# A change to a kernel

A Trainium2 kernel in raw Bass. Each change is traced through the code before it is run; then its result is given, and at the end why.

## The inputs

From the reference program:

~~~python
D_MODEL = 2048
BATCH = 1
SEQ = 256
DEPTH = 1
DEC_BATCH = 8
DEC_SEQ = 1
PAST_LEN = 2048
PAGE_SIZE = 128
HEAD_DIM = 128
MIX_WIDTH = D_MODEL
NSA_WIDTH = MIX_WIDTH // 2
GDN_WIDTH = MIX_WIDTH - NSA_WIDTH
NSA_HEADS = NSA_WIDTH // HEAD_DIM
NSA_KV_HEADS = max(1, NSA_HEADS // 4)
NSA_GROUP = NSA_HEADS // NSA_KV_HEADS
KV_WIDTH = NSA_KV_HEADS * HEAD_DIM
CMP_BLOCK = 32
SEL_BLOCK = 64
CMP_PER_SEL = SEL_BLOCK // CMP_BLOCK
SEL_TOPN = 16
WINDOW = 512
NSA_Q_BLOCK = 64
CMP_HIDDEN = HEAD_DIM
GDN_HEADS = GDN_WIDTH // HEAD_DIM
CONV_WIDTH = 4
GDN_CHUNK = 64
PEER_HEADS = 8
PEER_NKEYS = 128
PEER_N_EXPERTS = PEER_NKEYS * PEER_NKEYS
PEER_QDIM = 256
PEER_TOPK = 16
PEER_BLOCK = 128
NORM_EPS = 1e-6
NEG_INF = -1e30
FORCE_SCORE = 1e4
IN_SPLITS = (NSA_WIDTH, 2 * KV_WIDTH, 2 * KV_WIDTH, 2 * KV_WIDTH, 3 * NSA_HEADS,
             3 * GDN_WIDTH, GDN_WIDTH, GDN_HEADS, GDN_HEADS)
IN_COLS = sum(IN_SPLITS)
kernel_name = 'hybrid_nsa_gdn_peer_adaln_step'
~~~

The reference program's inputs, by name, type and shape:

~~~text
x_prompt: float32 [1, 256, 2048]
x_sample: float32 [8, 1, 2048]
cache_cmp_kv: float32 [1, 160, 128, 2, 2, 128]
cache_sel_kv: float32 [1, 160, 128, 2, 2, 128]
state_win_kv: float32 [1, 8, 512, 2, 2, 128]
state_conv: float32 [1, 8, 3, 3072]
state_gdn: float32 [1, 8, 8, 128, 128]
page_table: int32 [8, 16]
c_prompt: float32 [1, 2048]
c_sample: float32 [8, 2048]
w_ada: float32 [1, 2048, 12288]
b_ada: float32 [1, 12288]
norm_mix: float32 [1, 2048]
norm_ffn: float32 [1, 2048]
w_in: float32 [1, 2048, 6696]
cmp_pe: float32 [1, 2, 32, 128]
cmp_w1: float32 [1, 2, 32, 128, 128]
cmp_b1: float32 [1, 2, 128]
cmp_w2: float32 [1, 2, 128, 128]
conv_w: float32 [1, 4, 3072]
gdn_a_log: float32 [1, 8]
gdn_dt_bias: float32 [1, 8]
gdn_norm: float32 [1, 128]
w_out: float32 [1, 2048, 2048]
peer_wq: float32 [1, 2048, 2048]
peer_keys: float32 [1, 2, 128, 128]
peer_u: float32 [1, 16384, 2048]
peer_v: float32 [1, 16384, 2048]
final_norm: float32 [2048]
~~~

## The kernel

This version passes the check below. Parts that the changes do not touch are left out, as marked.

~~~python
from contextlib import ExitStack
import numpy as np
import concourse.bass as bass
from concourse import mybir
from concourse.alu_op_type import AluOpType as ALU
F32 = mybir.dt.float32
I32 = mybir.dt.int32
U32 = mybir.dt.uint32
ACT = mybir.ActivationFunctionType
AX = mybir.AxisListType.X
P = 128
D = 2048
KD = D // P
T = 256
NT = T // P
NB = 8
TC = T + NB
HD = 128
HEADS = 8
KVH = 2
# ... lines 21 to 26 left out
CMP = 32
# ... lines 28 to 37 left out
SCALE = float(HD) ** -0.5
B_Q, B_CK, B_CV, B_SK, B_SV, B_WK, B_WV, B_GQ, B_GK, B_GV, B_Z, NBLK = 0, 8, 10, 12, 14, 16, 18, 20, 28, 36, 44, 52
# ... lines 40 to 79 left out
def layer_program(nc, io, outs):
    ctx = ExitStack()
    with ctx:
        sb = lambda name, shape, dt=F32: ctx.enter_context(nc.sbuf_tensor("sb_" + name, shape, dt))
        made = {}
        def sem(name):
            if name not in made:
                old_names, names = (FRONT, MIXING) if name in MIXING else (DELTA, EXPERTS)
                n = names.index(name) if name in names else len(old_names)
                made[name] = sem(old_names[n]) if n < len(old_names) else ctx.enter_context(nc.semaphore(name))
            return made[name]
# ... lines 91 to 94 left out
        work = sb("work", [P, 7168])
# ... lines 96 to 98 left out
        ident = sb("ident", [P, P])
        ones = sb("ones", [P, P])
# ... lines 101 to 111 left out
        ps = ctx.enter_context(nc.psum_tensor("ps", [P, 8, 512], F32))
        v3 = lambda t, off, a, b: t[:, off:off + a * b].rearrange("p (a b) -> p a b", b=b)
        v4 = lambda t, off, a, b, c: t[:, off:off + a * b * c].rearrange("p (a b c) -> p a b c", b=b, c=c)
        xT3, hT3, pT3 = v3(xT, 0, KD, TC), v3(hT, 0, KD, TC), v3(pT, 0, NBLK, TC)
# ... lines 116 to 122 left out
        peT = params[:, 2 * P + 51:2 * P + 115]
# ... lines 124 to 143 left out
        n_static = {}
        def step(eng, s, ins, by=1):
            ins.then_inc(s, by)
            n_static[s] = n_static.get(s, 0) + by
            eng.wait_ge(s, n_static[s])
        def mark(s, ins, by=1):
            ins.then_inc(s, by)
            n_static[s] = n_static.get(s, 0) + by
            return n_static[s]
# ... lines 153 to 159 left out
        def bank(i):
            return ps[:, i, :]
# ... lines 162 to 253 left out
        def pe_x(pe, t):
            row, rows, got = ((xrow, P, "x_in"), (xrow2, P, "x2_in"), (xrow_s, NB, "xs_in"))[t]
# ... lines 256 to 278 left out
        def dve_setup(dve):
# ... lines 280 to 284 left out
            c = sem("first_steps")
# ... lines 286 to 293 left out
        def dve_x(dve, t):
            rows = (P, P, NB)[t]
            for k4 in range(KD // 4):
                n = 4 * t + k4
                dve.wait_ge(sem("x_blocks"), n + 1)
                dve.tensor_copy(xT3[:, 4 * k4:4 * k4 + 4, t * P:t * P + rows],
                                bank(n % 2).rearrange("p (k c) -> p k c", k=4)[:, :, 0:rows]).then_inc(sem("x_moved"), 1)
# ... lines 301 to 316 left out
        def act_norm(act, n, squares, x_ready, m_shift, bk=0):
# ... lines 318 to 321 left out
            act.activation(rstd, bank(bk)[:, 0:TC], ACT.Sqrt, bias=eps_col, scale=1.0 / D).then_inc(sem("root"), 1)
            for k in range(KD):
                act.wait_ge(sem("h_scaled"), KD * (n - 1) + k + 1)
                act.activation(hT3[:, k, 0:T], hT3[:, k, 0:T], ACT.Identity, bias=mod3[:, m_shift + k, 0:1]).then_inc(sem("h_prompt"), 1)
        def pe_norm(pe, n, q, squares, bk=0):
# ... lines 327 to 331 left out
        def dve_norm(dve, n, normT, m_shift, m_scale):
# ... lines 333 to 339 left out
            dve.tensor_tensor(hT3[:, :, T:TC], hT3[:, :, T:TC], mod3[:, m_shift:m_shift + KD, 1:9], ALU.add).then_inc(sem("h_sample"), 1)
# ... lines 341 to 415 left out
        def dve_in(dve):
# ... lines 417 to 421 left out
            for m in range(IN_ITEMS):
                for half in range(2):
                    dve.wait_ge(sem("proj_sum"), 8 + 2 * m + half + 1)
                    dve.tensor_scalar(pT3[:, B_GQ + 2 * m + half, :], bank(half)[:, 0:TC], 1.0, None, ALU.mult).then_inc(sem("proj_moved"), 1)
# ... lines 426 to 447 left out
        eG = cols("eG", 16)
        eGl = cols("eGl", 16)
        eGd = cols("eGd", 16)
        gt3, beta3, gl3 = v3(gt, 0, 3, 40), v3(beta, 0, 3, 8), v3(gl, 0, 3, 8)
        B2 = lambda ap, n: ap.unsqueeze(2).to_broadcast([ap.shape[0], ap.shape[1], n])
        B1 = lambda ap, n: ap.unsqueeze(1).to_broadcast([ap.shape[0], n, ap.shape[1]])
        state_slot = [(G_NEXT + 2 + i) % RING for i in range(2)]
        R = [v3(work, 1024 * i, HEADS, P) for i in range(7)]
        KR, VR, SG, AM, QK, PM, QM = R
# ... lines 457 to 483 left out
        def dve_conv(dve):
            c = sem("first_steps")
# ... lines 486 to 497 left out
            mark(sem("csum_ready"), dve.tensor_copy(stT[:, 0, 0:1], csum[:, 0, 0:1]))
            for b in range(24):
# ... lines 500 to 507 left out
                dve.scalar_tensor_tensor(t[:, 3:T], x[:, 0:T - 3], w(0), t[:, 3:T], ALU.mult, ALU.add).then_inc(sem("conv_sum"), 1)
        def act_conv(act):
            silu = [0]
            def conv_silu():
                b = silu[0]
                if b < 24:
                    act.wait_ge(sem("conv_sum"), b + 1)
                    act.activation(qkv3[:, b, 0:T], ctmp[b % 4], ACT.Silu).then_inc(sem("conv_silu"), 1)
                    silu[0] += 1
            for n in range(20):
                act.wait_ge(sem("proj_sum"), 8 + 32 + n + 1)
                act.activation(pT3[:, n, :], bank(n % 2)[:, 0:TC], ACT.Copy).then_inc(sem("proj_moved"), 1)
                if n == 3:
                    act.wait_ge(sem("csum_ready"), 1)
                    act.activation(qkv3[:, :, T:TC], csum, ACT.Silu).then_inc(sem("csilu"), 1)
# ... lines 523 to 527 left out
            act.activation(pT3[:, B_Z:NBLK, :], pT3[:, B_Z:NBLK, :], ACT.Silu).then_inc(sem("z_ready"), 1)
        rootw = work[:, 4096:4096 + TC]
        root16 = rootw[0:16]
        def act_delta_gates(act):
# ... lines 532 to 539 left out
            act.activation(beta3, gt3[:, :, 24:32], ACT.Sigmoid).then_inc(sem("beta_ready"), 1)
            act.activation(v3(gates, 0, 3, 24), gt3[:, :, 0:24], ACT.Sigmoid).then_inc(sem("gates_ready"), 1)
            act.wait_ge(sem("sp_abs"), 1)
            act.activation(spb, spb, ACT.Exp, scale=-1.0).then_inc(sem("act_steps"), 1)
            act.activation(decay_in[:, 0:8], decay_in[:, 0:8], ACT.Exp).then_inc(sem("act_steps"), 1)
            act.wait_ge(sem("act_steps"), 2)
            act.activation(spb, spb, ACT.Ln, bias=ones[:, 0:1]).then_inc(sem("softplus"), 1)
# ... lines 547 to 558 left out
        def dve_delta_gates(dve):
            c = sem("first_steps")
# ... lines 561 to 569 left out
            for b in range(16):
                dve.wait_ge(sem("qk_spread"), b + 1)
                inverse = bank(1 + b % 4)[:, 0:TC]
                if b < 8:
                    dve.scalar_tensor_tensor(qkv3[:, b, :], qkv3[:, b, :], SCALE, inverse, ALU.mult, ALU.mult).then_inc(sem("qk_ready"), 1)
# ... lines 575 to 582 left out
            dve.tensor_tensor(eGd, spa[:, 0:16], bank(4)[:, 0:16], ALU.subtract).then_inc(sem("decay_left"), 1)
        def pe_delta_gates(pe):
            pe.wait_ge(sem("log_decay"), 1)
            pe.matmul(bank(4)[:, 0:16], upto[:], gl[:, 0:16], start=True, stop=True)
            pe.matmul(bank(4)[:, 16:32], ones[:], gl[:, 0:16], start=True, stop=True).then_inc(sem("decay_sums"), 1)
        def act_decay(act):
            act.wait_ge(sem("decay_left"), 1)
            act.activation(eG, bank(4)[:, 0:16], ACT.Exp).then_inc(sem("decay_exps"), 1)
            act.activation(eGl, bank(4)[:, 16:32], ACT.Exp).then_inc(sem("decay_exps"), 1)
            act.activation(eGd, eGd, ACT.Exp).then_inc(sem("decay_exps"), 1)
        col = lambda j: slice(j * P, (j + 1) * P)
        HALF = lambda u: slice(4 * u, 4 * u + 4)
        pair = lambda i: ps[:, i:i + 2, :].rearrange("p a (b c) -> p (a b) c", c=P)
        hb = lambda i, h: ps[:, i + h // 4, (h % 4) * P:(h % 4 + 1) * P]
        def pe_chunk(pe, j):
            n = lambda per, k=0: per * j + k
            pe.wait_ge(sem("sg_ready"), n(1, 1))
            if j:
                pe.wait_ge(sem("state_new"), 1)
                pe.wait_ge(sem("delta_out"), 1)
            for u in range(2):
                mm = pe.matmul(bank(u), upto[:], SG[:, HALF(u), :], start=True, stop=True)
            mm.then_inc(sem("decay_mm"), 1)
            for h in range(HEADS):
                mm = pe.matmul(hb(2, h), SG[:, h, :], upto[:], start=True, stop=True)
# ... lines 608 to 623 left out
            for h in range(HEADS):
                mm = pe.transpose(hb(2, h), qkv3[:, 8 + h, col(j)], ident[:])
            mm.then_inc(sem("rows_T"), 1)
            pe.wait_ge(sem("decay_moved"), n(3, 3))
            for h in range(HEADS):
                mm = pe.transpose(hb(4, h), qkv3[:, 16 + h, col(j)], ident[:])
# ... lines 630 to 632 left out
            for h in range(HEADS):
                mm = pe.transpose(hb(6, h), QM[:, h, :], ident[:])
            mm.then_inc(sem("p0_T"), 1)
            for l in range(1, 7):
                for u in range(2):
# ... lines 638 to 644 left out
                    for h in range(4 * u, 4 * u + 4):
                        mm = pe.matmul(hb(0, h), SG[:, h, :], PM[:, h, :], start=True, stop=True)
                    mm.then_inc(sem("y_mm"), 1)
                for u in range(2):
                    i = 2 * (6 * j + l - 1) + u
                    pe.wait_ge(sem("y_moved"), i + 1)
                    if l == 1:
                        pe.wait_ge(sem("rows_moved"), n(2, 2))
# ... lines 653 to 656 left out
                    mm.then_inc(sem("py_mm"), 1)
# ... lines 658 to 667 left out
            for u in range(2):
                pe.wait_ge(sem("r_ready"), n(2, u + 1))
                for h in range(4 * u, 4 * u + 4):
                    mm = pe.matmul(hb(6, h), PM[:, h, :], VR[:, h, :], start=True, stop=True)
                mm.then_inc(sem("vn_mm"), 1)
            pe.wait_ge(sem("qg_ready"), n(1, 1))
            pe.wait_ge(sem("kd_ready"), n(1, 1))
# ... lines 675 to 683 left out
            mm.then_inc(sem("s_mm"), 1)
        def act_chunk(act, j):
            n = lambda per, k=0: per * j + k
            if j:
                act.wait_ge(sem("vn_used"), 1)
            for i, dst in enumerate((AM, QK, YV)):
                act.wait_ge(sem("decay_mm"), n(3, i + 1))
                if i == 2:
                    act.wait_ge(sem("qk_ready"), 16)
                act.activation(dst, pair(2 * i), ACT.Exp).then_inc(sem("decay_moved"), 1)
            for i, dst in enumerate((KR, VR)):
                act.wait_ge(sem("rows_T"), n(2, i + 1))
                act.activation(dst, pair(2 + 2 * i), ACT.Copy).then_inc(sem("rows_moved"), 1)
            act.wait_ge(sem("p0_T"), n(1, 1))
            act.activation(PM, pair(6), ACT.Copy).then_inc(sem("p0_ready"), 1)
            act.wait_ge(sem("q_scaled"), n(1, 1))
            for l in range(1, 7):
                for u in range(2):
                    i = 2 * (6 * j + l - 1) + u
                    act.wait_ge(sem("y_mm"), i + 1)
                    if l > 1:
                        act.wait_ge(sem("yq_mm"), 2 * (5 * j + l - 2) + u + 1)
                    act.activation(YV[:, HALF(u), :], v3(bank(u), 0, 4, P), ACT.Copy).then_inc(sem("y_moved"), 1)
            act.wait_ge(sem("py_mm"), 12 * (j + 1))
            for u in range(2):
                act.wait_ge(sem("vn_mm"), n(2, u + 1))
                act.activation(YV[:, HALF(u), :], v3(bank(6 + u), 0, 4, P), ACT.Copy).then_inc(sem("vn_moved"), 1)
        def dve_chunk(dve, j):
            n = lambda per, k=0: per * j + k
            c = sem("first_steps")
# ... lines 714 to 717 left out
            dve.tensor_tensor(SG, B1(above[:], HEADS), B2(gl3[:, j, :], P), ALU.mult).then_inc(sem("sg_ready"), 1)
            dve.wait_ge(sem("decay_moved"), n(3, 1))
            step(dve, c, dve.tensor_tensor(AM, AM, B1(above[:], HEADS), ALU.mult))
            step(dve, c, dve.tensor_tensor(AM, AM, B2(beta3[:, j, :], P), ALU.mult))
# ... lines 722 to 724 left out
            step(dve, c, dve.tensor_tensor(SG, AM, B1(levels[:, 0:P], HEADS), ALU.mult))
            dve.sem_inc(sem("am_ready"), 1)
            dve.tensor_tensor(QM, B1(ident[:], HEADS), SG, ALU.subtract).then_inc(sem("q0_ready"), 1)
            dve.wait_ge(sem("q0_ready"), n(1, 1))
            for u in range(2):
                dve.tensor_tensor(SG[:, HALF(u), :], AM[:, HALF(u), :], B1(levels[:, P:2 * P], 4), ALU.mult).then_inc(sem("level_ready"), 1)
# ... lines 731 to 735 left out
            dve.tensor_tensor(qkv3[:, 0:8, col(j)], qkv3[:, 0:8, col(j)], YV, ALU.mult).then_inc(sem("q_scaled"), 1)
            dve.wait_ge(sem("q_scaled"), n(1, 1))
            dve.sem_inc(sem("qg_ready"), 1)
# ... lines 739 to 745 stand in the diff
                        dve.wait_ge(sem("p0_ready"), n(1, 1))
                    dve.wait_ge(sem("py_mm"), i + 1)
                    dve.tensor_tensor(PM[:, HALF(u), :], PM[:, HALF(u), :], v3(bank(2 + u), 0, 4, P), ALU.subtract).then_inc(sem("p_new"), 1)
                    if l < 6:
                        dve.tensor_tensor(SG[:, HALF(u), :], AM[:, HALF(u), :], B1(levels[:, (l + 1) * P:(l + 2) * P], 4), ALU.mult
# ... lines 751 to 764 stand in the diff
            dve.tensor_copy(mix3[:, 8:16, col(j)], pair(0)).then_inc(sem("delta_out"), 1)
            dve.wait_ge(sem("s_mm"), n(1, 1))
            dve.sem_inc(sem("vn_used"), 1)
            if j:
                dve.tensor_tensor(SS, SS, pair(4), ALU.add).then_inc(sem("state_new"), 1)
            else:
                dve.tensor_copy(SS, pair(4)).then_inc(sem("state_new"), 1)
            dve.wait_ge(sem("state_new"), j + 1)
        def pool_delta(pool):
# ... lines 774 to 779 left out
                pool.dma_start(outs["win_s"][0, b, 0:WIN - 1].rearrange("(a w) s h d -> a (w s h d)", a=7),
                               io["state_win_kv"][0, b, 1:WIN].rearrange("(a w) s h d -> a (w s h d)", a=7)).then_inc(sem("win_copied"), 16)
            pool.wait_ge(sem("state_new"), 2)
# ... lines 783 to 793 stand in the diff
            r = pT[:, dead[0]:dead[0] + n]
            dead[0] += n
            assert dead[0] <= B_Z * TC
            return r
        w2b, hpart, hidp, ckTp, cvp, cmpk = old(256), old(256), old(32), old(16), old(256), old(2 * CMP * 17)
        egb, krows, vrow = old(64), [old(P), old(P)], old(P)
        vdiag = [v3(old(512), 0, 4, P) for i in range(2)]
# ... lines 801 to 809 stand in the diff
            m8 = ident[0:8, 0:8].unsqueeze(2).to_broadcast([8, 8, 8])
            g8 = gdiag.rearrange("p (t b h) -> p t b h", t=2, b=8)
# ... lines 812 to 820 stand in the diff
            step(dve, c, dve.tensor_tensor(dt1, ks[:, :, 0], egb, ALU.mult))
# ... lines 822 to 828 stand in the diff
            dve.wait_ge(sem("rows_clear"), 4)
            for u in range(2):
                step(dve, c, dve.tensor_copy(krows[u][32 * u:32 * u + 32], bank(3)[32 * u:32 * u + 32, 0:128]))
            dve.tensor_copy(vrow[0:64], bank(3)[0:64, 128:256]).then_inc(sem("step_rows_moved"), 1)
            dve.wait_ge(sem("step_rows_moved"), 1)
        def dve_vdiag(dve, a):
            if a >= 2:
                dve.wait_ge(sem("outer"), 2 * (a - 1))
            dve.tensor_tensor(vdiag[a % 2], vrow.unsqueeze(1).to_broadcast([P, 4, P]), B2(fold[:, 4 * a:4 * a + 4], P), ALU.mult
# ... lines 838 to 849 left out
                dve.tensor_tensor(mix3[:, 8 + h, :], mix3[:, 8 + h, :], bank(4 + h % 4)[:, 0:TC], ALU.mult).then_inc(sem("o_normed"), 1)
        def dve_o_gate(dve, h):
# ... lines 852 to 879 stand in the diff
                pe.wait_ge(sem("outer_added"), a)
            for u in range(2):
# ... lines 882 to 887 left out
        def pe_o_spread(pe, heads):
            pe.wait_ge(sem("o_inverse"), 1)
            for h in heads:
                if h >= 4:
                    pe.wait_ge(sem("o_normed"), h - 3)
                pe.matmul(bank(4 + h % 4)[:, 0:TC], ident[:, h:h + 1].to_broadcast([P, P]), oroots, start=True, stop=True
# ... lines 894 to 905 stand in the diff
                for j in range(4):
                    p = 32 * u + 4 * a + j
                    s = ring[:, u, (4 * a + j) * P:(4 * a + j + 1) * P]
                    mv = act.activation(s, s, ACT.Copy, scale=egb[:, p:p + 1])
            mv.then_inc(sem("decayed_act"), 1)
        def act_o_squares(act):
            act.wait_ge(sem("delta_out"), 3)
# ... lines 913 to 922 left out
        out_sems.update(states_out=32)
# ... lines 924 to 926 left out
        def enter(eng, n):
            eng.wait_ge(sem("phase_open"), n)
            eng.drain()
# ... lines 930 to 935 left out
        kvr = work[:, 0:3072].rearrange("p (t c d) -> p t c d", t=NT, d=HD)
        kvs = v3(work, 3072, 12, HD)[0:NB]
        cmpk3 = v3(cmpk, 0, 2 * CMP, 17)
        cvp3 = cvp.rearrange("p (h d) -> p h d", h=KVH)[0:NCP]
# ... lines 940 to 942 left out
        dist3, cdist3, cseen3 = v3(dist, 0, NT, T), v3(cdist, 0, NT, NCP), v3(cseen, 0, NT, NCP)
# ... lines 944 to 949 left out
        def pool_att_consts(pool):
            c = sem("att_consts")
            for t in range(NT):
                step(pool, c, pool.iota(dist3[:, t, :], [[-1, T]], base=t * P, channel_multiplier=1, allow_small_or_imprecise_dtypes=True))
                step(pool, c, pool.affine_select(out=dist3[:, t, :], in_=dist3[:, t, :], compare_op=ALU.is_ge, fill=FAR, base=t * P,
                                                 pattern=[[-1, T]], channel_multiplier=1))
                step(pool, c, pool.iota(cdist3[:, t, :], [[-CMP, NCP]], base=t * P - (CMP - 1), channel_multiplier=1,
                                        allow_small_or_imprecise_dtypes=True))
                step(pool, c, pool.affine_select(out=cseen3[:, t, :], in_=ones[:, 0:NCP], compare_op=ALU.is_ge, fill=0.0,
                                                 base=t * P - (CMP - 1), pattern=[[-CMP, NCP]], channel_multiplier=1))
# ... lines 960 to 965 stand in the diff
            step(pool, sem("hpart_clear"), pool.memset(hpart, 0.0))
            pool.wait_ge(sem("kv_rows"), 9)
            for i, name in enumerate(("cmp", "sel", "win")):
                pool.dma_start(outs[name + "_p"][0, 0].rearrange("(t p) s h d -> p t (s h d)", p=P),
                               kvr.rearrange("p t c d -> p t (c d)")[:, :, 512 * i:512 * i + 512]).then_inc(sem("kv_out"), 16)
                to = outs[name + "_s"][0, :, 0] if i < 2 else outs["win_s"][0, :, WIN - 1]
                pool.dma_start(to.rearrange("b s h d -> b (s h d)"), kvs.rearrange("p c d -> p (c d)")[:, 512 * i:512 * i + 512]).then_inc(sem("kv_out"), 16)
        out_sems.update(win_copied=16 * NB, kv_out=96)
        def sp_w1(sp):
            for s in range(2):
                sp.wait_ge(sem("proj_sum"), 8 + 52)
# ... lines 977 to 996 stand in the diff
                for l4 in range(CMP // 4):
                    for g in range(4):
                        l = 4 * l4 + g
                        mm = pe.matmul(bank(4)[32 * g:32 * g + 17, s * P:(s + 1) * P], cmpk3[:, s * CMP + l, :],
# ... lines 1001 to 1007 stand in the diff
                mm = pe.matmul(bank(4)[:, 256 + s * 96:256 + (s + 1) * 96], hpart[:, s * P:(s + 1) * P], fold, start=True, stop=True)
# ... lines 1009 to 1015 stand in the diff
            for h in range(KVH):
                mm = pe.matmul(bank(4)[0:NCP, 128 + h * HD:256 + h * HD], hidp[:, 16 + h * NCP:16 + (h + 1) * NCP], w2b[:, HD:2 * HD],
# ... lines 1018 to 1020 left out
            pe.wait_ge(sem("kv_rows"), 9)
            pe_o_spread(pe, range(4))
            pe.wait_ge(sem("q_scaled_att"), 1)
            def scores(i):
                t, h = divmod(i, HEADS)
                kh, nk = h // 4, P * (t + 1)
                q = pT3[:, h, col(t)]
                if i >= 2:
                    pe.wait_ge(sem("score_read"), i - 1)
                pe.matmul(bank(i % 2)[:, 0:nk], q, pT3[:, B_SK + kh, 0:nk], start=True, stop=True)
                pe.matmul(bank(i % 2)[:, nk:2 * nk], q, pT3[:, B_WK + kh, 0:nk], start=True, stop=True)
# ... lines 1032 to 1034 left out
            def outputs(i):
                t, h = divmod(i, HEADS)
# ... lines 1037 to 1040 left out
                for k in range(2 * (t + 1)):
                    br, kt = divmod(k, t + 1)
                    pe.matmul(bank(7)[:, 0:P], kvr[:, kt, (6 if br == 0 else 10) + kh, :], PT[i % 2][:, k, :], start=k == 0, stop=False)
# ... lines 1044 to 1049 left out
            for i in range(N_ATT):
# ... lines 1051 to 1057 left out
                for k in range(2 * (t + 1)):
                    pe.transpose(bank(4 + i % 2)[:, k * P:(k + 1) * P], s[:, k * P:(k + 1) * P], ident[:])
                pe.transpose(bank(6)[0:NCP, 0:P], s[:, 512:520], ident[:]).then_inc(sem("pt_T"), 1)
                if i >= 1:
                    outputs(i - 1)
                if i + 2 < 8:
                    pe_outer(pe, i + 2)
# ... lines 1065 to 1090 stand in the diff
            act_decays(act, 2)
            def exps(i):
                t = i // HEADS
# ... lines 1094 to 1096 left out
                for br, sl in ((1, slice(0, nk)), (2, slice(nk, 2 * nk)), (0, slice(512, 520))):
                    act.activation(score[i % 3][:, sl], score[i % 3][:, sl], ACT.Exp, bias=top[:, br:br + 1],
# ... lines 1099 to 1109 left out
                    exps(i + 2)
                if i + 3 < 8:
                    act_decays(act, i + 3)
# ... lines 1113 to 1124 stand in the diff
            for g in range(4):
                mv = dve.tensor_copy(hpart[32 * g:32 * g + 17, :], bank(4)[32 * g:32 * g + 17, 0:256])
            mv.then_inc(sem("hpart_moved"), 1)
            dve_vdiag(dve, 1)
            dve.wait_ge(sem("hidp_sum"), 1)
            dve.tensor_tensor(hid_bias.unsqueeze(2), v3(bank(4), 256, 2, 96)[:, :, 16:17], cb1T.unsqueeze(2), ALU.add).then_inc(sem("hid_bias_ready"), 1)
# ... lines 1131 to 1133 left out
            def tops(i):
                t, h = divmod(i, HEADS)
# ... lines 1136 to 1148 left out
            def move(i):
                t, h = divmod(i, HEADS)
# ... lines 1151 to 1158 left out
            for i in range(N_ATT):
                t, h = divmod(i, HEADS)
# ... lines 1161 to 1166 left out
                dve.tensor_tensor(two, two, B2(total[:, 1:3], nk), ALU.mult)
# ... lines 1168 to 1191 left out
        PTs3, PTw3 = pT3[:, 20:28, 0:96], pT3[:, 36:40, 0:96]
# ... lines 1193 to 1197 left out
        unfold = [pT3[:, 40 + h, 0:96] for h in range(KVH)]
        pvs = [pT3[:, 42 + 2 * i:44 + 2 * i, 0:P] for i in range(2)]
# ... lines 1200 to 1219 left out
        half_count = lambda i: sum(16 * KVH * (TOPN - 1) if picked_item(k) else 16 for k in range(i % 3, i + 1, 3))
# ... lines 1221 to 1225 left out
        def load_picked(eng, i, blocks):
            half_free(eng, i)
            kv, b = (0, i - 4) if i < 16 else (1, i - 16)
            for h in range(KVH):
                for s in blocks:
                    at_ = 16 * (KVH * b + h) + s
# ... lines 1232 to 1234 left out
        def sp_samp(sp):
# ... lines 1236 to 1238 left out
            for i in range(N_HALVES):
                if i == 3:
                    for b in range(NB):
                        sp.dma_start(pages16[KVH * b:KVH * b + KVH], io["page_table"][b:b + 1, :].to_broadcast([KVH, PAGES])).then_inc(sem("pages16_in"), 16)
# ... lines 1243 to 1278 left out
        def dve_samp_consts(dve):
# ... lines 1280 to 1299 left out
            dve.tensor_copy(mix_s3[:, 8:16, :], mix3[:, 8:16, T:TC]).then_inc(sem("samp_ready"), 1)
        def dve_samp(dve):
# ... lines 1302 to 1304 left out
            dve.tensor_copy(qpad.rearrange("p (a k c) -> p a k c", k=KVH, c=68)[:, :, :, 0:4],
                            new_q.rearrange("p (k g) b -> p b k g", k=KVH)).then_inc(sem("qpad_ready"), 1)
# ... lines 1307 to 1352 left out
            dve.wait_ge(c, n_static[c])
# ... lines 1354 to 1394 left out
        def act_samp_front(act):
            act.wait_ge(sem("samp_top"), 1)
            act.activation(scmp, scmp, ACT.Exp, bias=stop_[:, 0:1], accum_out=stotal[:, 0:1]).then_inc(sem("samp_exp"), 1)
            yield
        def act_samp(act):
# ... lines 1400 to 1413 left out
            act.activation(swin, swin, ACT.Exp, bias=stop_[:, 2:3], accum_out=stotal[:, 2:3]).then_inc(sem("samp_exp"), 1)
            act.activation(ssel, ssel, ACT.Exp, bias=stop_[:, 1:2], accum_out=stotal[:, 1:2]).then_inc(sem("samp_exp"), 1)
# ... lines 1416 to 1580 left out
        def pe_samp_rest(pe):
            for half_ in range(2):
# ... lines 1583 to 1600 left out
                if half_ == 0:
                    pe.wait_ge(sem("third_squares"), 1)
                    pe.matmul(bank(7)[:, 0:NB], ones[:], square_s, start=True, stop=True).then_inc(sem("third_square"), 1)
# ... lines 1604 to 1635 left out
        def norm_squares(act, n, quarters=range(4)):
            lo, w, squares, scl_, rstd_, bk = norm_at[n]
# ... lines 1638 to 1640 left out
        def norm_shift(act, n):
            lo, w, squares, scl_, rstd_, bk = norm_at[n]
            act.wait_ge(sem("square_sum"), n)
            act.activation(rstd_, bank(bk)[:, 0:w], ACT.Sqrt, bias=eps_col, scale=1.0 / D).then_inc(sem("root"), 1)
# ... lines 1645 to 1647 left out
        def norm_sum(pe, n, q):
            lo, w, squares, scl_, rstd_, bk = norm_at[n]
# ... lines 1650 to 1654 left out
        def norm_scale(dve, n):
            c = sem("norm_steps")
            lo, w, squares, scl_, rstd_, bk = norm_at[n]
# ... lines 1658 to 1774 left out
        def rows_T(pe, n):
            src, t, q, dst = quads[n]
# ... lines 1777 to 1782 left out
        def rows_moved(act, n):
            src, t, q, dst = quads[n]
            r = P if t is not None else NB
            act.wait_ge(sem("rows_mm"), n + 1)
            act.activation(dst[:, 4 * q:4 * q + 4, :], R3(bank(6 + n % 2))[0:r], ACT.Copy).then_inc(sem("rows_out"), 1)
# ... lines 1788 to 1850 left out
        def act_exp(act, t):
            act.wait_ge(sem("top_diff"), t + 1)
            b = bestv[t] if t < NT else bestv[NT][0:ROWS]
            act.activation(b, b, ACT.Exp).then_inc(sem("best_exp"), 1)
        def dve_head(dve, r, t, h, src):
            c = sem("dve_steps")
            def top16(chains):
                for lo in (0, 8):
                    for v, i_, s in chains:
                        mark(c, dve.max(out=v[:, lo:lo + 8], in_=s))
                    dve.wait_ge(c, n_static[c])
                    for v, i_, s in chains:
                        mark(c, dve.max_index(out=U32v(i_[:, lo:lo + 8]), in_max=v[:, lo:lo + 8], in_values=s))
                    dve.wait_ge(c, n_static[c])
                    if lo == 0:
                        for v, i_, s in chains:
                            mark(c, dve.match_replace(out=s, in_to_replace=v[:, 0:8], in_values=s, imm_value=LOWEST))
                        dve.wait_ge(c, n_static[c])
# ... lines 1869 to 1880 left out
            dve.wait_ge(c, n_static[c])
            for half in range(2):
                mark(c, dve.tensor_tensor(pick[half][0:r], pick[half][0:r], B1(topf[0:r, half], TOPK), ALU.mult))
            dve.wait_ge(c, n_static[c])
            for half in range(2):
                mark(c, dve.tensor_reduce(ids[0:r, half], pick[half][0:r], AX, ALU.add))
            dve.wait_ge(c, n_static[c])
# ... lines 1888 to 1895 left out
        def dve_differences(dve, t):
            c = sem("dve_steps")
            r, nh = (P, HEADS) if t < NT else (ROWS, 1)
            dve.wait_ge(c, n_static[c])
            step(dve, c, dve.tensor_copy(esum[0:r, 0:nh], bestv[t][0:r, 0:nh, 0]))
            dve.tensor_tensor(bestv[t][0:r], bestv[t][0:r], B2(esum[0:r, 0:nh], TOPK), ALU.subtract).then_inc(sem("top_diff"), 1)
# ... lines 1902 to 1916 left out
        def dve_dots(dve, t, n0, n1):
            for n in range(n0, n1):
                rows, here, count = rows_at("u", t, n)
# ... lines 1920 to 1958 left out
        def dve_samp_rest(dve):
# ... lines 1960 to 1988 left out
            dve.wait_ge(c, n_static[c])
# ... lines 1990 to 2007 left out
        def dve_window(dve):
# ... lines 2009 to 2034 left out
            dve.tensor_tensor(wexp_s, B1(own_mask, HEADS), B2(weight_s, 32), ALU.mult).then_inc(sem("weights_s"), 1)
# ... lines 2036 to 2328 left out
        def pe_ids(pe, t):
            pe.wait_ge(sem("ids_here"), t + 1)
            pe.wait_ge(sem("experts_ready"), HEADS * (t + 1))
            pe.transpose(bank(4)[:, 0:P], eid_rows, ident[:]).then_inc(sem("ids_T"), 1)
        def pe_weights(pe, t):
            pe.wait_ge(sem("weighted"), t + 1)
            pe.transpose(bank(4)[:, P:2 * P], weight, ident[:]).then_inc(sem("weighted_T"), 1)
        def pe_token(pe, t, n):
            i, j, last = (n // 32, n % 32, 31) if t < NT else (0, n, HEADS - 1)
            G = G_OF[t, i]
            rows, here, count = rows_at("v", t, n)
# ... lines 2340 to 2348 left out
            for q in range(4):
                mm = pe.matmul(bank(G % 2)[32 * q:32 * q + 32, :], w, rows[:, 512 * q:512 * q + 512], start=j == 0, stop=j == last)
# ... lines 2351 to 2431 left out
        out_sems.update(y_out=16, y_done=32)
        @block.sync
        def _(sp):
# ... lines 2435 to 2437 left out
            enter(sp, 1)
# ... lines 2439 to 2441 left out
            enter(sp, 2)
# ... lines 2443 to 2446 left out
        @block.scalar
        def _(act):
# ... lines 2449 to 2458 stand in the diff
                stage(act)
            enter(act, 2)
# ... lines 2461 to 2467 left out
        @block.tensor
        def _(pe):
# ... lines 2470 to 2479 stand in the diff
                stage(pe)
            enter(pe, 2)
            pe_window(pe)
        @block.vector
        def _(dve):
# ... lines 2485 to 2494 stand in the diff
                stage(dve)
            enter(dve, 2)
# ... lines 2497 to 2530 left out
~~~

## The check

Each version is built for the chip and then run in the instruction-level simulator with its race detector on. The run must end, and the outputs must be finite and agree with the reference within bounds. A version can fail by a data race, a semaphore race, a deadlock, NaN or inf, wrong values, a read of memory that it has not written, or a refusal by the build. The simulator fills memory that was never written with NaN and refuses most reads of bytes that still belong to an earlier tile. The race detector takes semaphore waits and drains, with what follows from them, as order. Queue order serves between TensorE's matmuls and transposes, except in the row-tile case below; on another engine it does not order a compute instruction's write after an earlier compute instruction's read, whatever the distance. It also counts as data races, when nothing orders them, two engines on one PSUM bank and 32-partition quadrant, reads included; two matmuls from different row tiles of one tiling mode into one bank and quadrant; and two Pool instructions in which different Q7 cores both read or both write the same 16 partitions, the cores being counted from each operand's start partition. A wait on an engine's compute instruction covers its earlier compute instructions. Most reads of SBUF or PSUM bytes last written under another tensor's name are refused, padding included.

## Change 1, to the kernel above

~~~diff
--- before.py
+++ after.py
@@ -739,7 +739,16 @@
             dve.wait_ge(sem("rows_moved"), n(2, 1))
             dve.wait_ge(sem("decay_exps"), 3)
             dve.tensor_tensor(KR, KR, B2(v3(eGd, 0, 2, 8)[:, j, :], P), ALU.mult).then_inc(sem("kd_ready"), 1)
+            if j:
+                dve.tensor_tensor(v3(eG, 0, 2, 8)[:, 1, :], v3(eG, 0, 2, 8)[:, 1, :], beta3[:, 1, :], ALU.mult).then_inc(sem("kd_ready"), 1)
             for l in range(1, 7):
+                if l in (3, 4):
+                    dve.wait_ge(sem("rows_moved"), n(2, 2))
+                    vb = dve.tensor_tensor(VR[:, HALF(l - 3), :], VR[:, HALF(l - 3), :], B2(beta3[:, j, HALF(l - 3)], P), ALU.mult)
+                    if j:
+                        mark(c, vb)
+                    else:
+                        vb.then_inc(sem("r_ready"), 1)
                 for u in range(2):
                     i = 2 * (6 * j + l - 1) + u
                     if l == 1:
@@ -751,14 +760,13 @@
                                           ).then_inc(sem("level_ready"), 1)
                         dve.wait_ge(sem("yq_mm"), 2 * (5 * j + l - 1) + u + 1)
                         dve.tensor_tensor(QM[:, HALF(u), :], QM[:, HALF(u), :], v3(bank(4 + u), 0, 4, P), ALU.subtract).then_inc(sem("q_new"), 1)
-            dve.wait_ge(sem("rows_moved"), n(2, 2))
-            for u in range(2):
-                if j:
+            if j:
+                dve.wait_ge(c, n_static[c])
+                for u in range(2):
                     dve.wait_ge(sem("ks_mm"), u + 1)
                     step(dve, c, dve.tensor_tensor(SG[:, HALF(u), :], v3(bank(2 + u), 0, 4, P), B2(v3(eG, 0, 2, 8)[:, j, HALF(u)], P), ALU.mult))
-                    step(dve, c, dve.tensor_tensor(VR[:, HALF(u), :], VR[:, HALF(u), :], SG[:, HALF(u), :], ALU.subtract))
-                dve.tensor_tensor(VR[:, HALF(u), :], VR[:, HALF(u), :], B2(beta3[:, j, HALF(u)], P), ALU.mult).then_inc(sem("r_ready"), 1)
-            if j:
+                    dve.tensor_tensor(VR[:, HALF(u), :], VR[:, HALF(u), :], SG[:, HALF(u), :], ALU.subtract).then_inc(sem("r_ready"), 1)
+                dve_step_inputs(dve)
                 dve.wait_ge(sem("o_mm"), 2)
                 step(dve, c, dve.tensor_tensor(SS, SS, B2(v3(eGl, 0, 2, 8)[:, j, :], P), ALU.mult))
             dve.wait_ge(sem("o_mm"), n(1, 1))
@@ -783,11 +791,11 @@
             pool.dma_start(outs["gdn_p"][0, 0].rearrange("h d e -> d h e"), SS).then_inc(sem("state_out"), 16)
         out_sems.update(crows_out=32, conv_copied=16, state_out=16)
         W = lambda a, n: work[:, a:a + n]
-        kq2 = W(0, 128)
-        kq3 = v3(work, 0, 64, 2)
-        vcol, prod, betab = W(128, 64), W(192, 64), W(320, 64)
-        gdiag = work[0:8, 384:512]
-        dt1, vn, dt2 = W(576, 64), W(640, 64), W(704, 64)
+        kq2 = W(6144, 128)
+        kq3 = v3(work, 6144, 64, 2)
+        vcol, prod, betab = W(6272, 64), W(6336, 64), W(6464, 64)
+        gdiag = work[0:8, 6528:6656]
+        dt1, vn, dt2 = W(6720, 64), W(6784, 64), W(6848, 64)
         ks_rows = W(2048, 2048)
         dead = [B_GQ * TC]
         def old(n):
@@ -801,9 +809,9 @@
         osq, oroots = v3(old(HEADS * TC), 0, HEADS, TC), old(TC)
         oroot = oroots[0:HEADS]
         bh = lambda ap: ap.rearrange("p (b h) -> p h b", h=HEADS)
-        def dve_step(dve):
+        def dve_step_inputs(dve):
             c = sem("first_steps")
-            dve.wait_ge(sem("s_mm"), 2)
+            dve.wait_ge(sem("py_mm"), 24)
             for i, blk in enumerate((B_GK, B_GQ)):
                 step(dve, c, dve.tensor_copy(bh(kq2.rearrange("p (a t) -> p a t", t=2)[:, :, i]), pT3[:, blk:blk + 8, T:TC]))
             step(dve, c, dve.tensor_copy(bh(vcol), pT3[:, B_GV:B_GV + 8, T:TC]))
@@ -812,9 +820,17 @@
             step(dve, c, dve.tensor_tensor(g8[:, 0], m8, B1(gl3[0:8, 2, :], 8), ALU.mult))
             step(dve, c, dve.tensor_tensor(g8[:, 1], m8, B1(beta3[0:8, 2, :], 8), ALU.mult))
             dve.tensor_tensor(prod, kq3[:, :, 0], kq3[:, :, 1], ALU.mult).then_inc(sem("step_ready"), 1)
+        def dve_step(dve):
+            c = sem("first_steps")
             for i in (0, 2):
                 dve.wait_ge(sem("ks_rows_mm"), i + 1)
-                dve.tensor_copy(ks_rows[:, 512 * i:512 * i + 512], bank(4 + i)).then_inc(sem("ks_rows_dve"), 1)
+                dve.tensor_copy(ks_rows[:, 512 * i:512 * i + 512], bank(ks_bank[i])).then_inc(sem("ks_rows_dve"), 1)
+                if i == 0:
+                    for s in range(2):
+                        dve.tensor_copy(cmpk3[:, s * CMP:(s + 1) * CMP, 0:16].rearrange("p l (h n) -> p l h n", h=KVH),
+                                        pT3[:, 8 + 2 * s:10 + 2 * s, 0:T].rearrange("p h (n l) -> p l h n", l=CMP)).then_inc(sem("cmpk_ready"), 1)
+                    dve.tensor_copy(cmpk3[:, :, 16:17], peT.unsqueeze(2)).then_inc(sem("cmpk_ready"), 1)
+            dve.tensor_scalar(pT3[:, 0:8, :], pT3[:, 0:8, :], SCALE, None, ALU.mult).then_inc(sem("q_scaled_att"), 1)
             dve.wait_ge(sem("step_ks"), 1)
             dve.wait_ge(sem("egb_ready"), 2)
             ks = ps[:, 4:8, :].rearrange("p a (b c) -> p (a b) c", c=32)
@@ -822,7 +838,7 @@
             step(dve, c, dve.tensor_tensor(vn, vcol, dt1, ALU.subtract))
             dve.tensor_tensor(vn, vn, betab, ALU.mult).then_inc(sem("vn_ready"), 1)
             dve.wait_ge(sem("vn_ready"), 1)
-            step(dve, c, dve.tensor_tensor(dt1, vn, bank(1)[:, 0:64], ALU.mult))
+            step(dve, c, dve.tensor_tensor(dt1, vn, bank(3)[:, 256:320], ALU.mult))
             step(dve, c, dve.tensor_tensor(dt2, ks[:, :, 1], egb, ALU.mult))
             dve.tensor_tensor(mix3[:, 8:16, T:TC], bh(dt1), bh(dt2), ALU.add).then_inc(sem("delta_out"), 1)
             dve.wait_ge(sem("step_rows"), 1)
@@ -852,28 +868,46 @@
             dve.wait_ge(sem("o_normed"), HEADS)
             dve.wait_ge(sem("z_ready"), 1)
             dve.scalar_tensor_tensor(mix3[:, 8 + h, :], mix3[:, 8 + h, :], gnT, pT3[:, B_Z + h, :], ALU.mult, ALU.mult).then_inc(sem("delta_mixed"), 1)
+        ks_bank = (6, 7, 4, 5)
+        def kv_turn(pe, n, bk):
+            t, i = divmod(n, 3)
+            rows = P if t < 2 else NB
+            for c in range(4):
+                mm = pe.transpose(bank(bk)[0:rows, c * P:(c + 1) * P], pT3[:, 8 + 4 * i + c, t * P:t * P + rows], ident[:])
+            mm.then_inc(sem("kv_T"), 1)
+        def kv_rows(act, n, bk):
+            t, i = divmod(n, 3)
+            act.wait_ge(sem("kv_T"), n + 1)
+            rows = P if t < 2 else NB
+            dst = kvr[:, t, 4 * i:4 * i + 4, :] if t < 2 else kvs[:, 4 * i:4 * i + 4, :]
+            act.activation(dst, v3(bank(bk), 0, 4, P)[0:rows], ACT.Copy).then_inc(sem("kv_rows"), 1)
         def pe_step(pe):
             pe.wait_ge(sem("step_ready"), 1)
-            pe.wait_ge(sem("state_new"), 2)
-            pe.wait_ge(sem("delta_out"), 2)
-            pe.matmul(bank(0)[:, 0:128], ones[0:8, :], gdiag, start=True, stop=True).then_inc(sem("step_bc"), 1)
-            pe.matmul(bank(1)[:, 0:64], ones[:], prod, start=True, stop=True)
+            pe.matmul(bank(2)[:, 0:128], ones[0:8, :], gdiag, start=True, stop=True).then_inc(sem("step_bc"), 1)
+            pe.matmul(bank(3)[:, 256:320], ones[:], prod, start=True, stop=True)
             for p in range(64):
                 if p % 32 == 0:
                     full_at(pe, G_NEXT + 2 + p // 32)
+                if p == 32:
+                    pe.wait_ge(sem("state_new"), 2)
                 g, t4 = p % 4, p // 4
-                mm = pe.matmul(bank(4 + t4 // 4)[32 * g:32 * g + 32, (t4 % 4) * P:(t4 % 4 + 1) * P], W(2 * p, 32),
+                mm = pe.matmul(bank(ks_bank[t4 // 4])[32 * g:32 * g + 32, (t4 % 4) * P:(t4 % 4 + 1) * P], W(6144 + 2 * p, 32),
                                ring[:, state_slot[p // 32], (p % 32) * P:(p % 32 + 1) * P], start=True, stop=True)
                 if p % 16 == 15:
                     mm.then_inc(sem("ks_rows_mm"), 1)
+            pe.wait_ge(sem("delta_out"), 2)
+            kv_turn(pe, 0, 0)
             pe.wait_ge(sem("ks_rows_dve"), 2)
             pe.wait_ge(sem("ks_rows_act"), 2)
             for t4 in range(16):
                 mm = pe.transpose(bank(4 + t4 // 4)[:, (t4 % 4) * P:(t4 % 4 + 1) * P], ks_rows[:, t4 * P:(t4 + 1) * P], ident[:])
             mm.then_inc(sem("step_ks"), 1)
+            kv_turn(pe, 1, 1)
             pe.wait_ge(sem("vn_ready"), 1)
             pe.transpose(bank(3)[0:64, 0:128], kq3[:, :, 0], ident[:])
             pe.transpose(bank(3)[0:64, 128:256], vn, ident[:]).then_inc(sem("step_rows"), 1)
+            pe.wait_ge(sem("kv_rows"), 1)
+            kv_turn(pe, 2, 0)
         def pe_outer(pe, a):
             pe.wait_ge(sem("vdiag_ready"), a + 1)
             if a:
@@ -894,12 +928,14 @@
                           ).then_inc(sem("o_spread"), 1)
         def act_step(act):
             act.wait_ge(sem("step_bc"), 1)
-            act.activation(egb, bank(0)[:, 0:64], ACT.Exp).then_inc(sem("egb_ready"), 1)
-            act.activation(betab, bank(0)[:, 64:128], ACT.Copy).then_inc(sem("egb_ready"), 1)
+            act.activation(egb, bank(2)[:, 0:64], ACT.Exp).then_inc(sem("egb_ready"), 1)
+            act.activation(betab, bank(2)[:, 64:128], ACT.Copy).then_inc(sem("egb_ready"), 1)
             for i in (1, 3):
                 act.wait_ge(sem("ks_rows_mm"), i + 1)
-                act.activation(ks_rows[:, 512 * i:512 * i + 512], bank(4 + i), ACT.Copy).then_inc(sem("ks_rows_act"), 1)
+                act.activation(ks_rows[:, 512 * i:512 * i + 512], bank(ks_bank[i]), ACT.Copy).then_inc(sem("ks_rows_act"), 1)
+            kv_rows(act, 0, 0)
             act.wait_ge(sem("step_ks"), 1)
+            kv_rows(act, 1, 1)
             act.wait_ge(sem("egb_ready"), 1)
         def act_decays(act, a):
             for u in range(2):
@@ -960,6 +996,7 @@
                 step(pool, c, pool.affine_select(out=cdist3[:, t, :], in_=cdist3[:, t, :], compare_op=ALU.is_ge, fill=FAR,
                                                  base=t * P - (CMP - 1), pattern=[[-CMP, NCP]], channel_multiplier=1))
         def pool_att(pool):
+            pool.wait_ge(sem("s_mm"), 2)
             pool.wait_ge(sem("step_ready"), 1)
             for tile in (krows[0], krows[1], vrow, oroots):
                 step(pool, sem("rows_clear"), pool.memset(tile, 0.0))
@@ -977,20 +1014,11 @@
                 sp.dma_start(ring[:, (G_W1 + s) % RING, :].rearrange("p (l e) -> p l e", e=HD),
                              io["cmp_w1"][0, s].rearrange("l d e -> d l e")).then_inc(full[(G_W1 + s) % RING], 16)
         def sp_w2(sp):
+            sp.wait_ge(sem("s_mm"), 2)
             sp.wait_ge(sem("step_ready"), 1)
             sp.dma_start(w2b.rearrange("p (s d) -> p s d", s=2), io["cmp_w2"][0].rearrange("s e d -> e s d")).then_inc(sem("w2b_in"), 16)
         def pe_kv(pe):
             pe.wait_ge(sem("step_rows_moved"), 1)
-            def kv_turn(n):
-                t, i = divmod(n, 3)
-                rows = P if t < 2 else NB
-                if n >= 3:
-                    pe.wait_ge(sem("kv_rows"), n - 2)
-                for c in range(4):
-                    mm = pe.transpose(bank(5 + n % 3)[0:rows, c * P:(c + 1) * P], pT3[:, 8 + 4 * i + c, t * P:t * P + rows], ident[:])
-                mm.then_inc(sem("kv_T"), 1)
-            for n in range(3):
-                kv_turn(n)
             pe.wait_ge(sem("cmpk_ready"), 3)
             for s in range(2):
                 full_at(pe, G_W1 + s)
@@ -1001,7 +1029,7 @@
                                        ring[:, (G_W1 + s) % RING, l * HD:(l + 1) * HD], start=l4 == 0, stop=l4 == CMP // 4 - 1)
             mm.then_inc(sem("hpart_sum"), 1)
             for n in range(3, 6):
-                kv_turn(n)
+                kv_turn(pe, n, 5 + n % 3)
             pe_outer(pe, 0)
             pe.wait_ge(sem("hpart_moved"), 1)
             for s in range(2):
@@ -1009,7 +1037,8 @@
             mm.then_inc(sem("hidp_sum"), 1)
             pe_o_sums(pe)
             for n in range(6, 9):
-                kv_turn(n)
+                pe.wait_ge(sem("kv_rows"), n - 2)
+                kv_turn(pe, n, 5 + n % 3)
             pe.wait_ge(sem("hidp_ready"), 2)
             pe.wait_ge(sem("w2b_in"), 16)
             pe.matmul(bank(4)[:, 0:16], w2b[:, 0:HD], hidp[:, 0:16], start=True, stop=True)
@@ -1065,26 +1094,19 @@
             outputs(N_ATT - 1)
         def act_kv(act):
             act_decays(act, 0)
+            kv_rows(act, 2, 0)
             act_o_squares(act)
             act.wait_ge(sem("step_rows_moved"), 1)
-            def kv_rows(n):
-                t, i = divmod(n, 3)
-                act.wait_ge(sem("kv_T"), n + 1)
-                rows = P if t < 2 else NB
-                dst = kvr[:, t, 4 * i:4 * i + 4, :] if t < 2 else kvs[:, 4 * i:4 * i + 4, :]
-                act.activation(dst, v3(bank(5 + n % 3), 0, 4, P)[0:rows], ACT.Copy).then_inc(sem("kv_rows"), 1)
-            for n in range(3):
-                kv_rows(n)
             act_decays(act, 1)
             for n in range(3, 6):
-                kv_rows(n)
+                kv_rows(act, n, 5 + n % 3)
             act.wait_ge(sem("hid_bias_ready"), 1)
             for s in range(2):
                 act.activation(hidp[:, 16 * s:16 * s + 16], bank(4)[:, 256 + 96 * s:272 + 96 * s], ACT.Gelu_apprx_tanh,
                                bias=hid_bias[:, s:s + 1]).then_inc(sem("hidp_ready"), 1)
             act_o_root(act)
             for n in range(6, 9):
-                kv_rows(n)
+                kv_rows(act, n, 5 + n % 3)
             act.wait_ge(sem("cmpp_sum"), 1)
             act.activation(ckTp, bank(4)[:, 0:16], ACT.Copy).then_inc(sem("cmpp_moved"), 1)
             act.activation(cvp[0:NCP, :], bank(4)[0:NCP, 128:384], ACT.Copy).then_inc(sem("cmpp_moved"), 1)
@@ -1113,12 +1135,6 @@
         def dve_kv(dve):
             c = sem("dve_steps")
             dve_vdiag(dve, 0)
-            for s in range(2):
-                dve.tensor_copy(cmpk3[:, s * CMP:(s + 1) * CMP, 0:16].rearrange("p l (h n) -> p l h n", h=KVH),
-                                pT3[:, 8 + 2 * s:10 + 2 * s, 0:T].rearrange("p h (n l) -> p l h n", l=CMP)).then_inc(sem("cmpk_ready"), 1)
-            dve.tensor_copy(cmpk3[:, :, 16:17], peT.unsqueeze(2)).then_inc(sem("cmpk_ready"), 1)
-            dve.wait_ge(sem("att_consts"), 10)
-            dve.tensor_scalar(pT3[:, 0:8, :], pT3[:, 0:8, :], SCALE, None, ALU.mult).then_inc(sem("q_scaled_att"), 1)
             dve.wait_ge(sem("att_consts"), 10)
             dve.wait_ge(sem("hpart_sum"), 1)
             dve.wait_ge(sem("hpart_clear"), 1)
@@ -2449,10 +2465,10 @@
             for stage in (act_setup, act_early, act_in, act_conv, act_delta_gates, act_decay):
                 stage(act)
             leave(act, "act_left")
-            for j in range(NT):
-                act_chunk(act, j)
+            act_chunk(act, 0)
+            enter(act, 1)
+            act_chunk(act, 1)
             act_step(act)
-            enter(act, 1)
             act_kv(act)
             leave(act, "act_left")
             for stage in (act_out, act_queries):
@@ -2470,10 +2486,10 @@
             for stage in (pe_setup, pe_mods, pe_in, pe_delta_norm, pe_delta_gates):
                 stage(pe)
             leave(pe, "pe_left")
-            for j in range(NT):
-                pe_chunk(pe, j)
+            pe_chunk(pe, 0)
+            enter(pe, 1)
+            pe_chunk(pe, 1)
             pe_step(pe)
-            enter(pe, 1)
             pe_kv(pe)
             leave(pe, "pe_left")
             for stage in (pe_out, pe_queries):
@@ -2485,10 +2501,10 @@
             for stage in (dve_setup, dve_mods, dve_in, dve_conv, dve_delta_gates):
                 stage(dve)
             leave(dve, "dve_left")
-            for j in range(NT):
-                dve_chunk(dve, j)
+            dve_chunk(dve, 0)
+            enter(dve, 1)
+            dve_chunk(dve, 1)
             dve_step(dve)
-            enter(dve, 1)
             dve_kv(dve)
             leave(dve, "dve_left")
             for stage in (dve_samp_consts, dve_out, dve_queries):
~~~

### Trace

1. Hunks, in order.
- `dve_chunk`: for j=1, `eG[:,1,:]` times beta, with an extra `kd_ready`. The VR times beta moves into l=3 and l=4. The tail is rebuilt with `r_ready` on the subtraction, and `dve_step_inputs` is called there.
- Step operands (`kq2`, `vcol`, `prod`, `betab`, `gdiag`, `dt1`, `vn`, `dt2`) move from work 0.. to work 6144...
- `dve_step` is split: inputs wait for `py_mm` 24 in place of `s_mm` 2. The `cmpk3` copies and the Q scaling join `dve_step`, and `ks_rows` reads come from `ks_bank`.
- The prod broadcast is read from bank 3, columns 256:320, in place of bank 1.
- `kv_turn` and `kv_rows` become shared. `pe_step` uses banks 2, 3, (6,7,4,5), and kv turns 0, 1, 2 in banks 0, 1, 0.
- `act_step` reads bank 2 and runs kv rows 0 and 1.
- `pool_att` and `sp_w2` gain a wait on `s_mm` 2.
- `pe_kv`, `act_kv` and `dve_kv` lose what moved; one `att_consts` wait goes.
- `enter(…, 1)` moves between chunk 0 and chunk 1 on ACT, PE and DVE.

2. `kd_ready`. For j=0 there is one increment (value 1), for j=1 two (2, then 3). PE waits for `n(1, 1)`, that is 1 and 2. Value 2 comes from the KR product, issued before the eG product, both on DVE. KR is therefore ready when PE passes.

3. Is the new `eG` read before its write has landed? The later read is the SG product after `dve.wait_ge(c, n_static[c])`. The last marks before it are the VR products at l=3 and l=4, issued after the eG product, and a wait on an engine's compute instruction covers its earlier compute instructions. Closed by that wait.

4. The algebra for j=1: formerly beta·(V − eG·KS), now beta·V − (beta·eG)·KS. These are equal. For j=0, `r_ready` reaches 1 at l=3 and 2 at l=4, and PE waits for 1 and 2. For j=1 the two subtractions give 3 and 4, matching `n(2, u+1)`. The l=3 product waits for `rows_moved` 4, which is VR's copy.

5. Does writing work 6144.. overwrite a live buffer? R[6] is QM, 6144:7168. Its printed uses are the initial write that raises `q0_ready`, the p0 transposes and the level updates; for l=6 there is no QM update. `py_mm` reaches 24 after the last level of chunk 1, and the inputs wait for exactly that. The matmul lines themselves are left out. Extents: `dt2` ends at 6912, within 7168. The last lhsT is `W(6144 + 126, 32)`, ending at 6302, inside `vcol`, already written.

6. Can overlays of old `pT` columns be written while PE still reads chunk 1 operands? `step_ready` now comes before `o_mm` and `s_mm`. Pool memsets and the `w2b` DMA have new `s_mm` 2 waits. `egb` is written after `step_bc`, a PE instruction behind all of chunk 1, and `cmpk3` after `ks_rows_mm` 1, likewise behind it.

7. Banks in `pe_step`, first part. Bank 2 and bank 3 last held the ks products; DVE read them in waited steps before `r_ready` 3 and 4, and PE waited for both. Bank 6 (p=0..15) and bank 7 (p=16..31) held vn, read by ACT before `vn_moved`; the PE wait on it is in left-out lines. At p=32, t4=8 gives `ks_bank[2]` = 4, behind `state_new` 2, and the last, p=63, gives t4=15, bank 5. `kv_turn(pe, 0, 0)` follows `delta_out` 2, which releases banks 0 and 1.

8. `ks_rows` at 2048:4096 is SG and AM. ACT writes 2560:3072 after `ks_rows_mm` 2; DVE's last SG read is the subtraction carrying `r_ready` 4, which PE awaited. Transposes into banks 4 to 7 wait for `ks_rows_dve` 2 and `ks_rows_act` 2, so all four readers are done.

9. Bank 3, second part. The prod sum now sits in bank 3, all 128 partitions, columns 256:320. DVE runs:
`dve.tensor_tensor(vn, vn, betab, ALU.mult).then_inc(sem("vn_ready"), 1)`
`dve.wait_ge(sem("vn_ready"), 1)`
`step(dve, c, dve.tensor_tensor(dt1, vn, bank(3)[:, 256:320], ALU.mult))`.
PE runs:
`pe.wait_ge(sem("vn_ready"), 1)`
`pe.transpose(bank(3)[0:64, 0:128], kq3[:, :, 0], ident[:])`
`pe.transpose(bank(3)[0:64, 128:256], vn, ident[:])`.
Both sides are released by the same increment, `vn_ready` = 1.

10. Does anything else order the DVE read against the transposes? For read before write, PE would need a wait met by the `dt1` step or later. Between `step_ks` and the transposes PE has only `kv_turn(pe, 1, 1)` and the `vn_ready` wait, and the increment on `first_steps` is not waited for by PE. For write before read, DVE's first wait on the transposes is `step_rows` 1, after `delta_out` 3. So neither order exists. The columns are disjoint (0:256 against 256:320), but partitions 0..63 are quadrants 0 and 1 in both. The Trainium skill's PSUM page says a TensorE write and a VectorE read on one bank and quadrant collide even in disjoint columns, and that colliding readers mostly get wrong data. Before the change the sum was in bank 1, so the same timing was harmless. This suspicion stands as a fault.

11. kv turns. Turn 2 reuses bank 0 after `kv_rows` 1. Rows 0, 1 and 2 go to work 0:512, 512:1024 and 1024:1536, the old KR and part of VR, whose PE reads lie before these turns in the PE stream. Turns 3 to 5 use banks 5 to 7 after `step_rows_moved`, itself after DVE's `ks` reads. Turns 6 to 8 wait for `kv_rows` 4, 5, 6, which free banks 5, 6, 7.

12. Moved `enter`. `leave` still precedes chunk 0, so semaphores of the front phase were already out of use there. `kv_T`, `kv_rows`, `cmpk_ready` and `q_scaled_att` are used only after `enter(…, 1)`. The engine that raises `phase_open` is in left-out lines; if it waited for `state_new` 2 first there would be a hang, but no printed line shows that. The `pT3` blocks written by ACT are ordered for DVE and PE by their waits on later ACT activations, such as `decay_moved` and `y_moved`.

13. Weighing. Most of the moves are guarded: QM reuse by `py_mm` 24, overlays by `s_mm` 2, banks 4 and 5 by `state_new` 2. The one printed fault is bank 3, where the DVE read of the prod sum and the PE transposes both start from `vn_ready` 1 with no order between them. It holds on every schedule for a detector working from waits. The forecast is a data race of the PSUM bank kind, in the decode step after chunk 1. The hidden `phase_open` path is the lesser risk, a hang.

Verdict before the run: it fails with a data race (chance of passing: 4 in 100).

### Result

The version failed with a data race.

~~~text
PsumBankConflict: PSUM bank conflict (core 0): PE WRITE(ps) and the earlier DVE READ(ps) both use PSUM bank 3, partitions 0-31, and nothing orders them: the earlier instruction is DVE instruction #383 and engine PE is only synchronized with DVE instructions through #382.
Prior Instruction I-22220 : DVE TensorTensor wait:S[vn_ready]>=1 out=[dt.float32@sb_work_set+6720:[[7168, 128], [1, 64]]] in=[dt.float32@sb_work_set+6784:[[7168, 128], [1, 64]], dt.float32@ps_set+1792:[[4096, 128], [1, 64]]] op=AluOpType.mult  update:S[first_steps]++1
Current Instruction I-16020 :  PE Matmult wait:S[vn_ready]>=1 out=[dt.float32@ps_set+1536:[[4096, 64], [1, 128]]] in=[dt.float32@sb_ident_set:[[128, 128], [1, 128]], dt.float32@sb_work_set+6144:[[7168, 128], [2, 64]]] start_tensor_calc=True stop_tensor_calc=True is_transpose=True tile_size=(128, 64) tile_position=(0, 0) 
~~~

## Trying a fix

Steps 9 and 10 found it. `DVE instruction #383` is the `dt1` product reading bank 3 at columns 256:320; the PE write, known only through #382, is the `kq3` transpose. Both wait for `vn_ready` 1. PE needs a wait met after #383; `delta_out` 3 supplies it.

~~~diff
--- before.py
+++ after.py
@@ -905,4 +905,5 @@
             kv_turn(pe, 1, 1)
             pe.wait_ge(sem("vn_ready"), 1)
+            pe.wait_ge(sem("delta_out"), 3)
             pe.transpose(bank(3)[0:64, 0:128], kq3[:, :, 0], ident[:])
             pe.transpose(bank(3)[0:64, 128:256], vn, ident[:]).then_inc(sem("step_rows"), 1)
~~~

DVE waits for the `dt1` step before it issues the addition that raises `delta_out` to 3, so both transposes now follow the bank 3 read. The count is one per chunk plus one here. No cycle arises: DVE needs only `step_ks`, `egb_ready` and its own steps, all issued ahead of the new wait, and first waits for `step_rows` afterwards. The remaining risk is a hidden conflict in later kv turns or in `pe_outer`, whose banks are left out. Chance of passing: 84 in 100.

The patched version passed the check.

The run confirms that the fault is cured for the check; no chip ran the patched version. The wait orders more than needed: PE also waits for the `dt2` product and the `mix3` addition, which gives up their overlap with the transposes. The bank layout of the change stays. The forecast's "DVE needs only `step_ks`, `egb_ready` and its own steps" leaves out `ks_rows_mm` 1 and 3, which come earlier as well.

## Why change 1 failed

The rule that decides the case is in the check's text and on the Trainium skill's PSUM page: two engines on one bank and 32-partition quadrant need an order between them, reads included, whatever the columns. Before the change the sum was in `bank(1)`, away from the bank 3 transposes; that separation was the protection.

A chip would be exposed too: by that page such an overlap raises `PSUM_COLLISION` and colliding readers mostly get wrong data. Whether the two overlap in time there is not run.

The trace in hindsight. The forecast before the change was right, and steps 9 and 10 decided it. Recounted and sound: lhsT end 6270 + 32 = 6302, `dt2` end 6912, `kd_ready` 1, 2 and 3, p=63 in bank 5, and `kv_rows` waits 4, 5 and 6. Step 7 (PE's wait on `vn_moved`), step 5 (the last update matmuls) and step 12 (who raises `phase_open`) rested on left-out lines. The patched version keeps the moved `enter` calls and `py_mm` 24, so the doubt about a hang is settled for the simulator.

To carry over. When a matmul result is moved to another PSUM bank, list what the other engines and PE do in that bank on the same 32-partition quadrants. Check that a chain of waits orders each pair of accesses by two engines. For a PE write after a read, PE's wait must be met by the reader or by something ordered after it. An increment that only releases the reader gives no such order, and disjoint columns do not help.
